# A change to a kernel

A Trainium2 kernel in raw Bass. Each change is traced through the code before it is run; then its result is given, and at the end why.

## The inputs

From the reference program:

~~~python
D_MODEL = 1024
BATCH = 1
SEQ = 256
DEPTH = 2
DEC_BATCH = 1
DEC_SEQ = 64
PAST_LEN = 256
CHUNK = 64
EPS = 1e-6
F32 = jnp.float32
D_RNN = 512
RNN_BLOCKS = 8
RNN_BLOCK = D_RNN // RNN_BLOCKS
CONV_W = 4
LRU_C = 8.0
D_POOL = 512
POOL_WINDOWS = (2, 4, 8, 16)
POOL_GROUPS = 4
POOL_GROUP = D_POOL // POOL_GROUPS
POOL_HIST = 15
N_HEADS = 8
HEAD_DIM = 64
ROT_DIM = HEAD_DIM // 4
ROPE_THETA = 500000.0
D_ATT = N_HEADS * 2 * HEAD_DIM
Q_BLOCK = 128
N_BRANCH = 3
IN_COLS = 2 * D_RNN + D_POOL + 3 * D_ATT + N_BRANCH * D_MODEL
PEER_HEADS = 8
D_KEY = 256
N_KEYS = 128
N_EXPERTS = N_KEYS * N_KEYS
PEER_TOPK = 16
PEER_BLOCK = 256
kernel_name = 'hybrid_rglru_pool_diffattn_peer_stream_step'
~~~

The reference program's inputs, by name, type and shape:

~~~text
x_prompt: float32 [1, 256, 1024]
x_sample: float32 [1, 64, 1024]
cache_k: float32 [2, 1, 256, 8, 2, 64]
cache_v: float32 [2, 1, 256, 8, 128]
state_conv: float32 [2, 1, 3, 512]
state_lru: float32 [2, 1, 512]
state_pool: float32 [2, 1, 15, 512]
norm1_g: float32 [2, 1024]
w_in: float32 [2, 1024, 7680]
conv_w: float32 [2, 4, 512]
conv_b: float32 [2, 512]
lru_wa: float32 [2, 8, 64, 64]
lru_ba: float32 [2, 512]
lru_wx: float32 [2, 8, 64, 64]
lru_bx: float32 [2, 512]
lru_L: float32 [2, 512]
pool_w: float32 [2, 4, 128, 128]
pool_scale: float32 [2, 512]
lam_q1: float32 [2, 64]
lam_k1: float32 [2, 64]
lam_q2: float32 [2, 64]
lam_k2: float32 [2, 64]
subln_g: float32 [2, 128]
proj_a: float32 [2, 512, 1024]
proj_b: float32 [2, 512, 1024]
proj_c: float32 [2, 1024, 1024]
w_out: float32 [2, 1024, 1024]
norm2_g: float32 [2, 1024]
peer_wq: float32 [2, 1024, 2048]
peer_subkeys: float32 [2, 2, 128, 128]
peer_u: float32 [2, 16384, 1024]
peer_v: float32 [2, 16384, 1024]
final_g: float32 [1024]
~~~

## The kernel

This version passes the check below. Parts that the changes do not touch are left out, as marked.

~~~python
from contextlib import ExitStack
import numpy as np
import concourse.bass as bass
from concourse import mybir
F32 = mybir.dt.float32
U32 = mybir.dt.uint32
ALU = mybir.AluOpType
ACT = mybir.ActivationFunctionType
AX_X = mybir.AxisListType.X
P = 128
DEPTH, D_MODEL, SEQ, DEC_SEQ, PAST = 2, 1024, 256, 64, 256
TOK = SEQ + DEC_SEQ
TILES = 3
TOKD = TILES * P
KC = D_MODEL // P
D_RNN = D_POOL = 512
RC = D_RNN // P
CONV_W, POOL_HIST, CHUNK = 4, 15, 64
HEADS, HD = 8, 64
HW = 2 * HD
ROT = HD // 8
N_BRANCH = 3
COL_Q = 2 * D_RNN + D_POOL
COL_G = COL_Q + 3 * HEADS * HW
PH, NK, TOPK = 8, 128, 16
N_EXPERTS = NK * NK
EPS = 1e-6
LRU_C = 8.0
FAR = -1e30
LOW = -3e38
SCALE = HD ** -0.5
CONV_HIST = CONV_W - 1
XA_S = CONV_HIST + SEQ
XA_W = XA_S + CONV_HIST + DEC_SEQ
XC_W = XA_W - CONV_HIST
XQ_S = POOL_HIST + SEQ
XQ_W = XQ_S + POOL_HIST + DEC_SEQ
ROW = dict(conv_state=0, pool_state=3, lru_state=18, conv_w=19, conv_b=23, lru_ba=24, lru_bx=25,
           lru_L=26, pool_scale=27)
NROW = 28
ST_CP, ST_PP, ST_CS, ST_PS, ST_LP, ST_LS = 0, 3, 18, 21, 36, 37
UNIT = 256
SLOTS = 5
HB = D_RNN // UNIT
GB = D_MODEL // UNIT
GROUP = 4
RING = 12
ROW_UV = 2 * D_MODEL
EARLY = PH
PICKS_T = (TOPK, TOPK, TOPK // 2)
FIRST_LATE = PH * TOPK
PICKS = PH * sum(PICKS_T)
GROUPS = PICKS // GROUP
LATE_PICKS = PICKS_T[1] + PICKS_T[2]
UNITS = 3 * PH
RING_USES = [(PICKS - r + RING - 1) // RING for r in range(RING)]
N_DG = 8
FF_UNITS = ((0, 0), (0, 1), (2, 0), (2, 1), (1, 0), (1, 1))
FF_SLOT = (3, 4, 0, 1, 2, 3)
FF_NTH = (0, 0, 0, 0, 0, 1)
FF_USES = [1, 1, 1, 2, 1]
OUT_USES = [1, 1, 1, 1, 0]
Q_SLOT = (4, 3)
Q_USES = [0, 0, 0, PH // 2, PH // 2]
SLOT_USES = [FF_USES[i] + GB + OUT_USES[i] + Q_USES[i] for i in range(SLOTS)]
BEFORE_Q = [FF_USES[i] + GB + OUT_USES[i] for i in range(SLOTS)]
Q_BLOCKS = 2 * PH + 2
Q_BLOCK = [0, 2] + [2 * h + 2 for h in range(2, PH)]
Q_REST = 4
TURNS = 2
class Signal:
    def __init__(self, sem, per_layer, unit=1, start=0):
        self.sem, self.per_layer, self.unit, self.start = sem, per_layer, unit, start
    def at(self, l, n):
        return self.sem, (l * self.per_layer + n) * self.unit + self.start
def build(nc, x_prompt, x_sample, cache_k, cache_v, state_conv, state_lru, state_pool,
# ... lines 77 to 83 left out
    with ctx:
        def sb(name, shape, dt=F32):
            return ctx.enter_context(nc.sbuf_tensor(name, shape, dt))
        started = []
        def signal(name, per_layer, unit=1, start=0):
            s = Signal(ctx.enter_context(nc.semaphore(name)), per_layer, unit, start)
            if start:
                started.append(s)
            return s
        def landing(name, per_layer):
            return signal(name, per_layer, 16)
        def parts(name, size):
            t = sb(name, [P, size])
            used = [0]
            def cut(*shape, at=None):
                n = int(np.prod(shape))
                a = used[0] if at is None else at
                assert a + n <= size, (name, a, n)
                used[0] = a + n
                v = t[:, a:a + n]
                names = "abc"[:len(shape)]
                if len(shape) > 1:
                    v = v.rearrange(f"p ({' '.join(names)}) -> p {' '.join(names)}",
                                    **{names[i]: shape[i] for i in range(len(shape))})
                return v
            return cut
        X = sb("X", [P, TILES, D_MODEL])
        HT = sb("HT", [P, KC, TOKD])
        GC = sb("GC", [P, ROW_UV])
        G = GC[:, 0:D_MODEL]
        cut = parts("YT_HN", (4 + 4 + 8) * TOK)
        YT = cut(16, TOK)
        HN = cut(TILES, D_MODEL, at=0)
        DG = cut(N_DG, P)
        STG = cut(2, NK)
        STG2 = cut(2, NK)
        CAND = cut(TOPK, TOPK)
        CAND2 = cut(TOPK, TOPK)
        W = sb("W", [P, SLOTS, KC, UNIT])
        cut = parts("WQ_SALL", 2 * KC * 3 * HW)
        WQKV = cut(2, KC * 3 * HW)
        WQKV = [WQKV[:, i, :].rearrange("p (c n) -> p c n", c=KC) for i in range(2)]
        SALL = cut(TILES, 2 * PH, NK, at=0)
        cut = parts("MIX_RINGS", 8 * ROW_UV)
        MIX = cut(8, ROW_UV)
        UV = [MIX[:, i, :] for i in range(2, 8)] + [GC[:, :]] + [MIX[:, i, :] for i in range(2)]\
            + [W[:, i].rearrange("p c n -> p (c n)") for i in range(3)]
        UV_FREE = 6
        XA = cut(RC, XA_W, at=0)
        XC = cut(RC, XC_W)
        RG = cut(RC, XC_W)
        IG = cut(RC, XC_W)
        DEC = cut(RC, XC_W)
        XQ = cut(RC, XQ_W)
        S1 = cut(RC, XQ_W)
        S2 = cut(RC, XQ_W)
        OALL = cut(TILES, HEADS, HW)
        ZH = cut(2, TILES * 3 * HW)
        ZH = [ZH[:, i, :].rearrange("p (t n) -> p t n", t=TILES) for i in range(2)]
        SUMS = [(S1, S2)[c % 2][:, c, :] for c in range(RC)]
        POOL_PARTS = ((POOL_HIST, SEQ, 0), (XQ_S + POOL_HIST, DEC_SEQ, SEQ))
        MT = cut(KC, TOKD, at=0)
        cut(TILES * HEADS * HW)
        SG = cut(2, N_BRANCH, TOK)
        MTMP = cut(TOK)
        QT = cut(2, TOKD, at=0)
        KT = cut(2 * PAST + P)
        PR = [cut(2, P), cut(2, 2 * P), cut(2, PAST + DEC_SEQ)]
        PC = [cut(P), cut(2 * P), cut(3 * P)]
        PTA = cut(3 * P)
        PTB = cut(3 * P)
        SQ = cut(TILES, HW)
        rows = cut(D_RNN, at=10672)
        SKR = cut(2, NK)
        LAMV = cut(4, HD)
        POOLW = cut(RC, P)
        PT = sb("PT", [P, RC, NROW])
        nsp = sb("nsp", [P, RC])
        spt = sb("spt", [P, 3, RC])
        SKT = sb("SKT", [P, 2, NK])
        BDA = sb("BDA", [P, RC, P])
        BDX = sb("BDX", [P, RC, P])
        SO = sb("SO", [P, RC, P])
        SOT = sb("SOT", [P, D_RNN])
        LD = sb("LD", [P, 2])
        LE = sb("LE", [P, 2])
        neg_lam = sb("neg_lam", [P, 1])
        LCON = sb("LCON", [P, 3])
        SUBG = sb("SUBG", [P, 1])
        QS = sb("QS", [P, 2, TOKD])
# ... lines 174 to 177 left out
        ROTT = sb("ROTT", [P, TILES, 2, ROT])
        PINV = sb("PINV", [P, 4, TOK])
# ... lines 180 to 184 left out
        CKV = GC[:, D_MODEL:ROW_UV].rearrange("p (i a t e) -> p i a t e", i=2, a=2, t=2)
        CK = [CKV[:, i, 0] for i in range(2)]
        CV = [CKV[:, i, 1] for i in range(2)]
        HOT = sb("HOT", [P, 2, TOPK * TOPK])
# ... lines 189 to 193 left out
        MX = sb("MX", [P, 2, TOPK])
        IX = sb("IX", [P, 2, TOPK], U32)
        IXF = sb("IXF", [P, 2, TOPK])
        BS = sb("BS", [P, TOPK])
        BC = sb("BC", [P, TOPK], U32)
        CI = sb("CI", [P, 2, TOPK], U32)
        CIF = sb("CIF", [P, 2, TOPK])
        I12 = sb("I12", [P, 2, TOPK])
        IDF = sb("IDF", [P, TOPK])
        IDX = sb("IDX", [P, 2, TOPK], U32)
        BSM = sb("BSM", [P, TOPK])
        GEX = sb("GEX", [P, 2, TOPK])
        GSM = sb("GSM", [P, 2])
        GRC = sb("GRC", [P, 1])
        GATE = sb("GATE", [P, TOPK])
        AV = sb("AV", [P, GROUP])
        GV = sb("GV", [P, GROUP])
        WV = sb("WV", [P, GROUP])
        ps = ctx.enter_context(nc.psum_tensor("ps", [P, 8 * 512], F32))
        def bank(i, a=0, b=512):
            return ps[:, i * 512 + a:i * 512 + b]
# ... lines 215 to 219 left out
        w_in_slot = [landing(f"w_in_slot{i}", SLOT_USES[i]) for i in range(SLOTS)]
        w_used = [signal(f"w_used{i}", SLOT_USES[i], start=1) for i in range(SLOTS)]
# ... lines 222 to 257 left out
        kv_stored = signal("kv_stored", HEADS, start=1)
# ... lines 259 to 276 left out
        yt_ps = signal("yt_ps", HEADS)
# ... lines 278 to 284 left out
        x_done = signal("x_done", 2)
        xo_ps = signal("xo_ps", GB * TILES)
        xo_ev = signal("xo_ev", GB * TILES)
        pq_ps = signal("pq_ps", Q_BLOCKS)
        pq_ev = signal("pq_ev", Q_BLOCKS, start=2)
        sc_ps = signal("sc_ps", Q_BLOCKS)
        sc_ev = signal("sc_ev", Q_BLOCKS, start=2)
# ... lines 292 to 303 left out
        def xo_bank(n):
            return 6 + n % 2 if n < 2 * GB else n - 2 * GB
        def bcast(row):
            return row.partition_broadcast(P)
        def small_loads(l):
            def row(name, n=1):
                return rows[ROW[name]:ROW[name] + n, :]
            def diag(t, half):
                a = half * HD
                return t[a:a + HD, :, a:a + HD]
            def blocks(w, half):
                return w[l].rearrange("(c two) i j -> two i c j", two=2)[half]
# ... lines 316 to 338 left out
        NSMALL = 21
# ... lines 340 to 342 left out
        def _(sp):
# ... lines 344 to 348 left out
            def unit(l, slot, n, srcs):
                sp.wait_ge(*w_used[slot].at(l, n))
                at = 0
                for k, src in enumerate(srcs):
                    c = src.shape[0] // P
                    i = sp.dma_start(W[:, slot, at:at + c, :], src.rearrange("(c p) n -> p c n", p=P))
                    at += c
                    i.then_inc(w_in_slot[slot].sem, 16)
            with sp.Fori(0, DEPTH) as l:
                def ff_unit(u):
                    kind, j = FF_UNITS[u]
                    unit(l, FF_SLOT[u], FF_NTH[u],
                         [w_in[l, :, kind * D_RNN + j * UNIT:kind * D_RNN + (j + 1) * UNIT]])
# ... lines 362 to 388 left out
                with sp.Fori(0, GB) as i:
                    for b in range(N_BRANCH):
                        sp.wait_ge(*w_used[b].at(l, i + FF_USES[b]))
                        sp.dma_start(W[:, b, :, :],
                                     w_in[l, :, bass.ds(COL_G + b * D_MODEL + i * UNIT, UNIT)]
                                     .rearrange("(c p) n -> p c n", p=P)).then_inc(w_in_slot[b].sem, 16)
                    sp.wait_ge(*w_used[3].at(l, i + FF_USES[3]))
                    sp.dma_start(W[:, 3, 0:RC, :], proj_a[l, :, bass.ds(i * UNIT, UNIT)]
                                 .rearrange("(c p) n -> p c n", p=P)).then_inc(projab_in.sem, 16)
                    sp.dma_start(W[:, 3, RC:2 * RC, :], proj_b[l, :, bass.ds(i * UNIT, UNIT)]
                                 .rearrange("(c p) n -> p c n", p=P)).then_inc(w_in_slot[3].sem, 16)
                    sp.wait_ge(*w_used[4].at(l, i + FF_USES[4]))
                    sp.dma_start(W[:, 4, :, :], proj_c[l, :, bass.ds(i * UNIT, UNIT)]
                                 .rearrange("(c p) n -> p c n", p=P)).then_inc(w_in_slot[4].sem, 16)
                for u in range(GB):
                    unit(l, u, GB + FF_USES[u], [w_out[l, :, u * UNIT:(u + 1) * UNIT]])
                for h in range(PH):
                    slot = Q_SLOT[h % 2]
                    sp.wait_ge(*w_used[slot].at(l, BEFORE_Q[slot] + h // 2))
                    sp.dma_start(W[:, slot, :, :], peer_wq[l, :, h * UNIT:(h + 1) * UNIT]
                                 .rearrange("(c p) n -> p c n", p=P)).then_inc(w_in_slot[slot].sem, 16)
            sp.wait_ge(*layer_done.at(DEPTH, 0))
            sp.dma_start(G, bcast(final_g)).then_inc(gain_in.sem, 16)
            sp.wait_ge(y_ready.sem, 1)
# ... lines 413 to 416 left out
        def _(pool):
# ... lines 418 to 430 left out
            pool.iota(iota16[:, :], [[1, TOPK]], base=0, channel_multiplier=0,
                      allow_small_or_imprecise_dtypes=True).then_inc(setup.sem, 1)
            for n, base in enumerate((0, CHUNK, -CHUNK)):
                pool.affine_select(out=twins[:, :], in_=twins[:, :], compare_op=ALU.not_equal, fill=1.0,
# ... lines 435 to 465 left out
            def gathers(l, unit, half, first, picks, at):
                pool.wait_ge(*idx_ready.at(l, unit + 1))
                for j in range(picks):
                    r = (at + j) % RING
                    if isinstance(first, int) and first + j == UV_FREE:
                        pool.wait_ge(*hn_ready.at(l, 2 * TILES))
                        pool.wait_ge(*xo_ps.at(l, GB * TILES))
                    pool.wait_ge(*uv_free.at(l, first + (j + 1 - RING)))
                    pool.nop(nofuse=True)
                    pool.indirect_dma_start(UV[r], None, table,
                                            bass.IndirectOffsetOnAxis(IDX[:, half, j:j + 1], 0))\
                        .then_inc(uv_in[r].sem, 16)
            with pool.Fori(0, DEPTH) as l:
# ... lines 479 to 482 left out
                for dst, at, n in ((conv_prompt[l, 0], ST_CP, CONV_HIST), (pool_prompt[l, 0], ST_PP, POOL_HIST),
                                   (conv_sample[l, 0], ST_CS, CONV_HIST), (pool_sample[l, 0], ST_PS, POOL_HIST),
                                   (lru_prompt[l], ST_LP, 1), (lru_sample[l], ST_LS, 1)):
                    pool.dma_start(dst, SOT[at:at + n, :]).then_inc(so_out.sem, 16)
                for h in range(PH):
                    gathers(l, h, h % 2, h * TOPK, TOPK, h * TOPK)
# ... lines 489 to 497 left out
        def _(pe):
            pe.wait_ge(setup.sem, 13)
            def norm_turn(l, n, tiles):
                for t in tiles:
                    pe.wait_ge(*hn_ready.at(l, n * TILES + t + 1))
                    for a in range(TURNS):
                        done = (n * TILES + t) * TURNS + a
                        if done >= 2:
                            pe.wait_ge(*nt_ev.at(l, done - 1))
                        for c in range(KC // TURNS):
                            i = pe.transpose(bank(2 + a, c * P, (c + 1) * P),
                                             HN[:, t, (a * KC // TURNS + c) * P:(a * KC // TURNS + c + 1) * P],
                                             ident[:, :])
                        i.then_inc(nt_ps.sem, 1)
# ... lines 512 to 527 left out
            def gate(l, g, k, b):
                dc = g * 2 + k
                pe.wait_ge(*sg_ev.at(l, dc * N_BRANCH + (b + 1 - N_BRANCH)))
                if k == 0:
                    pe.wait_ge(*w_in_slot[b].at(l, g + FF_USES[b] + 1))
                for c in range(KC):
                    i = pe.matmul(bank(b, 0, TOK), W[:, b, c, k * P:(k + 1) * P], HT[:, c, 0:TOK],
                                  start=c == 0, stop=c == KC - 1)
                i.then_inc(gate_ps.sem, 1)
                if k == 1:
                    pe.drain().then_inc(w_used[b].sem, 1)
# ... lines 539 to 617 left out
            def experts(l, t, first, picks, at):
                for j in range(picks):
                    pe.wait_ge(*dg_ready.at(l, first + (j + 1)))
                    v = UV[(at + j) % RING][:, D_MODEL:ROW_UV]
                    for k in range(2):
                        i = pe.matmul(bank(2 * t + k), DG[:, (at + j) % N_DG, :], v[:, k * 512:(k + 1) * 512],
                                      start=False, stop=False, skip_group_check=True)
                    i.then_inc(uv_free.sem, 1)
            with pe.Fori(0, DEPTH) as l:
                norm_turn(l, 0, range(TILES))
                pe.wait_ge(*nt_ev.at(l, TILES * TURNS))
                def ff(u):
                    pe.wait_ge(*w_in_slot[FF_SLOT[u]].at(l, FF_NTH[u] + 1))
                    for k in range(2):
                        n = 2 * u + k
                        if n >= 2:
                            pe.wait_ge(*ff_ev.at(l, n - 1))
                        for c in range(KC):
                            i = pe.matmul(bank(4 + n % 2, 0, TOK), W[:, FF_SLOT[u], c, k * P:(k + 1) * P],
                                          HT[:, c, 0:TOK], start=c == 0, stop=c == KC - 1)
                        i.then_inc(ff_ps.sem, 1)
                    pe.drain().then_inc(w_used[FF_SLOT[u]].sem, 1)
# ... lines 640 to 684 left out
                for hh in range(HEADS):
                    if hh >= 2:
                        pe.wait_ge(*yt_ev.at(l, hh - 1))
                    for t in range(TILES):
                        i = pe.transpose(bank(6 + hh % 2, t * P, (t + 1) * P), OALL[:, t, hh, :], ident[:, :])
                    i.then_inc(yt_ps.sem, 1)
                pe.wait_ge(*yt_ev.at(l, HEADS))
                pe.nop(nofuse=True)
                def merge(g, last):
                    for b in range(N_BRANCH):
                        gate(l, g, 1, b)
                    branches(l, g, 0)
                    if not last:
                        for b in range(N_BRANCH):
                            gate(l, g + 1, 0, b)
                    branches(l, g, 1)
                with pe.Fori(0, GB - 1) as g:
                    merge(g, False)
                merge(GB - 1, True)
                def output(t):
                    for u in range(GB):
                        n = t * GB + u
                        if t == 0:
                            pe.wait_ge(*w_in_slot[u].at(l, BEFORE_Q[u]))
                        if 2 <= n < 2 * GB:
                            pe.wait_ge(*xo_ev.at(l, n - 1))
                        for c in range(KC):
                            i = pe.matmul(bank(xo_bank(n), 0, UNIT), MT[:, c, t * P:(t + 1) * P], W[:, u, c, :],
                                          start=c == 0, stop=c == KC - 1)
                        i.then_inc(xo_ps.sem, 1)
                        if t == TILES - 1:
                            pe.drain().then_inc(w_used[u].sem, 1)
                def queries(n, k, slot, tiles, free):
                    a, b = tiles[0] * P, (tiles[-1] + 1) * P
                    pe.wait_ge(*pq_ev.at(l, n + (k - 1)))
                    for c in range(KC):
                        i = pe.matmul(bank(4 + k, 0, b - a), W[:, slot, c, k * P:(k + 1) * P], HT[:, c, a:b],
                                      start=c == 0, stop=c == KC - 1)
                    i.then_inc(pq_ps.sem, 1)
                    if free:
                        pe.drain().then_inc(w_used[slot].sem, 1)
                def key_scores(n, tiles):
                    for k in range(2):
                        pe.wait_ge(*pq_ev.at(l, n + (k + 1)))
                        pe.wait_ge(*sc_ev.at(l, n + (k - 1)))
                        for t in range(len(tiles)):
                            i = pe.matmul(bank(6 + k, t * P, (t + 1) * P), QS[:, k, t * P:(t + 1) * P],
                                          SKT[:, k, :], start=True, stop=True)
                        i.then_inc(sc_ps.sem, 1)
                pe.wait_ge(*mt_ready.at(l, 1))
                output(0)
                output(1)
                norm_turn(l, 1, [0])
                pe.wait_ge(*nt_ev.at(l, (TILES + 1) * TURNS))
                pe.wait_ge(*xo_ev.at(l, 2 * GB))
                pe.wait_ge(*w_in_slot[Q_SLOT[0]].at(l, BEFORE_Q[Q_SLOT[0]] + 1))
                for k in range(2):
                    queries(0, k, Q_SLOT[0], [0], False)
                key_scores(0, [0])
                output(2)
                pe.wait_ge(*xo_ev.at(l, GB * TILES))
                norm_turn(l, 1, [1, 2])
                pe.wait_ge(*nt_ev.at(l, 2 * TILES * TURNS))
                def head_queries(h):
                    slot, n = Q_SLOT[h % 2], Q_BLOCK[h]
                    pe.wait_ge(*w_in_slot[slot].at(l, BEFORE_Q[slot] + h // 2 + 1))
                    for k in range(2):
                        queries(n, k, slot, range(TILES), k == 1)
                    key_scores(n, range(TILES))
                head_queries(1)
                for k in range(2):
                    queries(Q_REST, k, Q_SLOT[0], [1, 2], k == 1)
                key_scores(Q_REST, [1, 2])
                head_queries(2)
                pe.wait_ge(*acc_clear.at(l, 1))
                for h in range(PH):
                    ahead, n = h + 3, 2 * h + 8
                    slot = Q_SLOT[ahead % 2]
                    for g in range(TOPK // GROUP):
                        at = h * TOPK + g * GROUP
                        experts(l, 0, at, GROUP, at)
                        if ahead < PH:
                            if g == 0:
                                pe.wait_ge(*w_in_slot[slot].at(l, BEFORE_Q[slot] + ahead // 2 + 1))
                            if g < 2:
                                queries(n, g, slot, range(TILES), g == 1)
                            if g == 2:
                                key_scores(n, range(TILES))
                pe.wait_ge(*acc_clear.at(l, 3))
                pe.nop(nofuse=True)
                with pe.Fori(0, PH) as h:
# ... lines 776 to 781 left out
        def _(act):
            act.wait_ge(setup.sem, 13)
            act.wait_ge(loaded_x.sem, 4 * 16)
            def squares(tiles):
                for t in tiles:
                    act.activation(HN[:, t, :], X[:, t, :], ACT.Square, accum_out=ss[:, t:t + 1])
                    act.drain()
                    act.activation(sd[:, t:t + 1], ss[:, t:t + 1], ACT.Sqrt, bias=eps_c[:, :], scale=1.0 / D_MODEL)\
                        .then_inc(sq_done.sem, 1)
            def turned(l, n, tiles):
                for t in tiles:
                    for a in range(TURNS):
                        act.wait_ge(*nt_ps.at(l, (n * TILES + t) * TURNS + a + 1))
                        act.activation(HT[:, a * KC // TURNS:(a + 1) * KC // TURNS, t * P:(t + 1) * P],
                                       bank(2 + a).rearrange("p (c k) -> p c k", k=P), ACT.Copy)\
                            .then_inc(nt_ev.sem, 1)
            def z_out(l, g, par, tiles):
                h = g * 2 + par
                for t in tiles:
                    if t == 0 and not (isinstance(g, int) and g == 0):
                        act.wait_ge(*att_done.at(l, g * 2 + (par - 1)))
                        act.wait_ge(*kv_stored.at(l, g * 2 + (par - 1)))
                    act.wait_ge(*z_ps.at(l, h * TILES + t + 1))
                    act.activation(ZH[par][:, t, :], bank((par * TILES + t) % 2, 0, 3 * HW), ACT.Copy)\
                        .then_inc(z_ev.sem, 1)
# ... lines 807 to 826 left out
            def exponents(l, unit, half):
                act.wait_ge(*best_ready.at(l, unit + 1))
                act.activation(GEX[:, half, :], BSM[:, :], ACT.Exp, accum_out=GSM[:, half:half + 1])\
                    .then_inc(gex_ready.sem, 1)
            def weights(l, t, group, first, at):
                act.wait_ge(*av_ready.at(l, group + 1))
                act.activation(GV[:, :], AV[:, :], ACT.Gelu).then_inc(gv_ready.sem, 1)
                act.wait_ge(*wv_ready.at(l, group + 1))
                for j in range(GROUP):
                    act.wait_ge(*uv_free.at(l, first + (j + 1 - N_DG)))
                    act.activation(DG[:, (at + j) % N_DG, :], (twins if t == 2 else ident)[:, :], ACT.Copy,
                                   scale=WV[:, j:j + 1]).then_inc(dg_ready.sem, 1)
            squares([0, 1])
            with act.Fori(0, DEPTH) as l:
# ... lines 841 to 895 left out
                act.activation(rso[:, :, :], sso[:, :, :], ACT.Sqrt, bias=eps_c[:, :], scale=1.0 / HW)\
                    .then_inc(sso_root.sem, 1)
                def gates(dc, k):
                    act.wait_ge(*m_ev.at(l, dc - 1))
                    for b in range(N_BRANCH):
                        act.wait_ge(*gate_ps.at(l, dc * N_BRANCH + b + 1))
                        act.activation(SG[:, k, b, :], bank(b, 0, TOK), ACT.Sigmoid).then_inc(sg_ev.sem, 1)
                gates(0, 0)
                for hh in range(HEADS):
                    act.wait_ge(*yt_ps.at(l, hh + 1))
                    act.activation(YT[:, 2 * RC + hh, :], bank(6 + hh % 2, 0, TOK), ACT.Copy, scale=SUBG[:, 0:1])\
                        .then_inc(yt_ev.sem, 1)
# ... lines 908 to 911 left out
                gates(2 * GB - 1, 1)
                def queries(n, k, tiles):
                    act.wait_ge(*pq_ps.at(l, n + (k + 1)))
                    act.activation(QS[:, k, 0:len(tiles) * P], bank(4 + k, 0, len(tiles) * P), ACT.Copy)\
                        .then_inc(pq_ev.sem, 1)
                def key_scores(n, row, tiles):
                    for k in range(2):
                        act.wait_ge(*sc_ps.at(l, n + (k + 1)))
                        to = SALL[:, tiles[0]:tiles[-1] + 1, bass.ds(row + k, 1), :]
                        act.activation(to.rearrange("p t a k -> p t (a k)"),
                                       bank(6 + k, 0, len(tiles) * P).rearrange("p (t k) -> p t k", t=len(tiles)),
                                       ACT.Copy).then_inc(sc_ev.sem, 1)
                for t in range(2):
                    act.wait_ge(*xo_ev.at(l, (t + 1) * GB))
                    squares([t])
                turned(l, 1, [0])
                for k in range(2):
                    queries(0, k, [0])
                key_scores(0, 0, [0])
                exponents(l, 0, 0)
                act.wait_ge(*xo_ev.at(l, TILES * GB))
                squares([2])
                turned(l, 1, [1, 2])
                for n, row, tiles in ((Q_BLOCK[1], 2, range(TILES)), (Q_REST, 0, [1, 2]),
                                      (Q_BLOCK[2], 4, range(TILES))):
                    for k in range(2):
                        queries(n, k, tiles)
                    key_scores(n, row, tiles)
                exponents(l, 1, 1)
                for h in range(PH):
                    ahead, n = h + 3, 2 * h + 8
                    for g in range(TOPK // GROUP):
                        at = h * TOPK + g * GROUP
                        weights(l, 0, at // GROUP, at, at)
                        if ahead < PH:
                            if 1 <= g < 3:
                                queries(n, g - 1, range(TILES))
                            if g == 3:
                                key_scores(n, ahead * 2, range(TILES))
                    exponents(l, h + 2, h % 2)
                def late_unit(h, i):
                    for g in range(PICKS_T[1 + i] // GROUP):
                        off = i * TOPK + g * GROUP
                        weights(l, 1 + i, h * (LATE_PICKS // GROUP) + (FIRST_LATE + off) // GROUP,
                                h * LATE_PICKS + (FIRST_LATE + off), FIRST_LATE + off)
# ... lines 957 to 970 left out
        def _(dve):
            dve.wait_ge(setup.sem, 13)
            dve.wait_ge(loaded_x.sem, 4 * 16)
            def fence():
                dve.drain()
            def normed(l, n, t):
                dve.wait_ge(*sq_done.at(l, n * TILES + t + 1))
                dve.reciprocal(rstd[:, t:t + 1], sd[:, t:t + 1])
                fence()
                dve.wait_ge(*gain_in.at(l, n + 1))
                dve.scalar_tensor_tensor(out=HN[:, t, :], in0=X[:, t, :], scalar=rstd[:, t:t + 1],
                                         in1=G, op0=ALU.mult, op1=ALU.mult).then_inc(hn_ready.sem, 1)
# ... lines 983 to 1025 left out
            def lists(t, h):
                return SALL[:, t, 2 * h:2 * h + 2, :] if isinstance(h, int) else SALL[:, t, bass.ds(h * 2, 2), :]
            def best_keys(t, h):
                dve.tensor_copy(STG, lists(t, h))
                fence()
                for a in range(2):
                    dve.max(out=MX[:, a, 0:8], in_=STG[:, a, :])
                fence()
                for a in range(2):
                    dve.match_replace(out=STG2[:, a, :], in_to_replace=MX[:, a, 0:8], in_values=STG[:, a, :],
                                      imm_value=LOW)
                    dve.max_index(out=IX[:, a, 0:8], in_max=MX[:, a, 0:8], in_values=STG[:, a, :])
                fence()
            def candidates():
                for a in range(2):
                    dve.max(out=MX[:, a, 8:16], in_=STG2[:, a, :])
                fence()
                for a in range(2):
                    dve.max_index(out=IX[:, a, 8:16], in_max=MX[:, a, 8:16], in_values=STG2[:, a, :])
                dve.tensor_tensor(CAND, MX[:, 0, :].unsqueeze(2).to_broadcast([P, TOPK, TOPK]),
                                  MX[:, 1, :].unsqueeze(1).to_broadcast([P, TOPK, TOPK]), ALU.add)
                fence()
                dve.max(out=BS[:, 0:8], in_=CAND.rearrange("p a b -> p (a b)"))
                dve.tensor_copy(IXF[:, :, :], IX[:, :, :])
                fence()
            def best_pairs(l, unit):
                flat, flat2 = (x.rearrange("p a b -> p (a b)") for x in (CAND, CAND2))
                dve.match_replace(out=flat2, in_to_replace=BS[:, 0:8], in_values=flat, imm_value=LOW)
                dve.max_index(out=BC[:, 0:8], in_max=BS[:, 0:8], in_values=flat)
                fence()
                dve.max(out=BS[:, 8:16], in_=flat2)
                fence()
                dve.max_index(out=BC[:, 8:16], in_max=BS[:, 8:16], in_values=flat2)
                if not isinstance(unit, int) or unit >= 1:
                    dve.wait_ge(*gex_ready.at(l, unit))
                dve.tensor_scalar(BSM[:, :], BS[:, :], BS[:, 0:1], None, ALU.subtract)\
                    .then_inc(best_ready.sem, 1)
                fence()
            def indices(t, half):
                dve.tensor_scalar(CI[:, 0, :], BC[:, :], 4, None, ALU.logical_shift_right)
                dve.tensor_scalar(CI[:, 1, :], BC[:, :], TOPK - 1, None, ALU.bitwise_and)
                fence()
                dve.tensor_copy(CIF[:, :, :], CI[:, :, :])
                fence()
                hot = [HOT[:, a, :].rearrange("p (k j) -> p k j", k=TOPK) for a in range(2)]
                for a in range(2):
                    dve.tensor_tensor(hot[a], CIF[:, a, :].unsqueeze(2).to_broadcast([P, TOPK, TOPK]),
                                      iota16[:, :].unsqueeze(1).to_broadcast([P, TOPK, TOPK]), ALU.is_equal)
                fence()
                for a in range(2):
                    dve.tensor_tensor(hot[a], hot[a], IXF[:, a, :].unsqueeze(1).to_broadcast([P, TOPK, TOPK]),
                                      ALU.mult)
                fence()
                for a in range(2):
                    dve.tensor_reduce(I12[:, a, :], hot[a], AX_X, ALU.add)
                fence()
                dve.scalar_tensor_tensor(out=IDF[:, :], in0=I12[:, 0, :], scalar=float(NK), in1=I12[:, 1, :],
                                         op0=ALU.mult, op1=ALU.add)
                fence()
                if t < 2:
                    dve.tensor_scalar(IDX[:, half, :], IDF[:, :], LCON[:, 2:3], None, ALU.add)
                else:
                    for i in range(2):
                        r = slice(i * CHUNK, (i + 1) * CHUNK)
                        dve.tensor_scalar(IDX[r, half, 0:8], IDF[r, i * 8:(i + 1) * 8], LCON[r, 2:3], None, ALU.add)
                dve.drain().then_inc(idx_ready.sem, 1)
            def gates(l, unit, half):
                dve.wait_ge(*gex_ready.at(l, unit + 1))
                dve.reciprocal(GRC[:, :], GSM[:, half:half + 1])
                fence()
                dve.tensor_scalar(GATE[:, :], GEX[:, half, :], GRC[:, :], None, ALU.mult)
                fence()
            def dots(l, t, use, at):
                for j in range(GROUP):
                    r, n = (at + j) % RING, (at + j) // RING
                    dve.wait_ge(*uv_in[r].at(l, use + (n + 1)))
                    u = UV[r][:, 0:D_MODEL]
                    dve.tensor_tensor_reduce(u, u, HN[:, t, :], 1.0, 0.0, ALU.mult, ALU.add, AV[:, j:j + 1])
                dve.drain().then_inc(av_ready.sem, 1)
            def weigh(l, t, g, group):
                dve.wait_ge(*gv_ready.at(l, group + 1))
                a = g * GROUP
                if t < 2:
                    dve.tensor_tensor(WV[:, :], GV[:, :], GATE[:, a:a + GROUP], ALU.mult)
                else:
                    for i in range(2):
                        r = slice(i * CHUNK, (i + 1) * CHUNK)
                        dve.tensor_tensor(WV[r, :], GV[r, :], GATE[r, i * 8 + a:i * 8 + a + GROUP], ALU.mult)
                dve.drain().then_inc(wv_ready.sem, 1)
            def early_unit(l, h):
                t, hh = (0, h + 2) if h + 2 < PH else (h + 3 - PH, 0)
                gates(l, h, h % 2)
                for g in range(TOPK // GROUP):
                    at = h * TOPK + g * GROUP
                    dots(l, 0, 0, at)
                    if g == 0:
                        dve.wait_ge(*sc_ev.at(l, Q_BLOCK[hh] + 2 if t == 0 else Q_BLOCKS))
                        best_keys(t, hh)
                    elif g == 1:
                        candidates()
                    elif g == 2:
                        best_pairs(l, h + 2)
                    else:
                        indices(t, h % 2)
                    weigh(l, 0, g, at // GROUP)
# ... lines 1131 to 1147 left out
            def clear(t):
                dve.memset(ps[:, D_MODEL * t:D_MODEL * (t + 1)], 0.0).then_inc(acc_clear.sem, 1)
            def add_experts(l, t, picks):
                dve.wait_ge(*uv_free.at(l, picks))
                dve.tensor_tensor(X[:, t, :], X[:, t, :], ps[:, D_MODEL * t:D_MODEL * (t + 1)], ALU.add)
            with dve.Fori(0, DEPTH) as l:
# ... lines 1154 to 1169 left out
                L = PT[:, :, ROW["lru_L"]]
# ... lines 1171 to 1281 left out
                        dve.tensor_tensor(m, MTMP, SG[:, k, 2, :], ALU.add).then_inc(m_ev.sem, 1)
                fence()
                dve.tensor_copy(MT[:, :, TOK:TOKD], MT[:, :, SEQ:TOK]).then_inc(mt_ready.sem, 1)
                def output(t):
                    for u in range(GB):
                        n = t * GB + u
                        dve.wait_ge(*xo_ps.at(l, n + 1))
                        x = X[:, t, u * UNIT:(u + 1) * UNIT]
                        dve.tensor_tensor(x, x, bank(xo_bank(n), 0, UNIT), ALU.add).then_inc(xo_ev.sem, 1)
                output(0)
                output(1)
                normed(l, 1, 0)
                normed(l, 1, 1)
                fence()
                dve.wait_ge(*sc_ev.at(l, 2))
                best_keys(0, 0)
                candidates()
                best_pairs(l, 0)
                indices(0, 0)
                output(2)
                normed(l, 1, 2)
                clear(0)
                dve.wait_ge(*sc_ev.at(l, Q_BLOCK[1] + 2))
                best_keys(0, 1)
                candidates()
                best_pairs(l, 1)
                indices(0, 1)
                clear(1)
                for h in range(PH):
                    early_unit(l, h)
                    if h + 2 == PH:
                        clear(2)
# ... lines 1314 to 1326 left out
_INS = ['x_prompt', 'x_sample', 'cache_k', 'cache_v', 'state_conv', 'state_lru', 'state_pool',
# ... lines 1328 to 1331 left out
_OUTS = [(1, 256, 1024), (1, 64, 1024),
         (2, 1, 256, 8, 2, 64), (2, 1, 256, 8, 128), (2, 1, 3, 512), (2, 1, 512), (2, 1, 15, 512),
         (2, 1, 64, 8, 2, 64), (2, 1, 64, 8, 128), (2, 1, 3, 512), (2, 1, 512), (2, 1, 15, 512)]
def constants():
    pos = np.concatenate([np.arange(SEQ), PAST + np.arange(DEC_SEQ), PAST + np.arange(DEC_SEQ)])
    inv = np.float32(500000.0) ** (-np.arange(ROT, dtype=np.float32) / np.float32(ROT))
    ang = pos.astype(np.float32)[:, None] * inv.astype(np.float32)[None, :]
    rot = np.stack([np.cos(ang), np.sin(ang)], axis=1).astype(np.float32).reshape(TILES, P, 2, ROT)
    t = np.concatenate([np.arange(SEQ), PAST + np.arange(DEC_SEQ)])
    counts = np.stack([np.minimum(t + 1, w) for w in (2, 4, 8, 16)])
    pool_inv = (1.0 / counts).astype(np.float32)
    lam = [0.8 - 0.6 * np.exp(-0.3 * l) for l in range(DEPTH)]
    lc = np.array([[x, 1.0 - x, l * N_EXPERTS] for l, x in enumerate(lam)], np.float32)
    return {"rot_table": rot, "pool_inv": pool_inv, "layer_consts": lc}
def kernel(**inputs):
# ... lines 1347 to 1353 left out
    for name, a in [(n, inputs[n]) for n in _INS] + list(constants().items()) + list(rows.items()):
        a = _np.ascontiguousarray(a)
        arrays[f"in_{name}_dram"] = a
        args.append(nc.dram_tensor(f"in_{name}_dram", a.shape, _mybir.dt.from_np(a.dtype), kind="ExternalInput").ap())
    for i, shape in enumerate(_OUTS):
        args.append(nc.dram_tensor(f"out_{i}_dram", shape, _mybir.dt.float32, kind="ExternalOutput").ap())
# ... lines 1360 to 1363 left out
~~~

## The check

Each version is built for the chip and then run in the instruction-level simulator with its race detector on. The run must end, and the outputs must be finite and agree with the reference within bounds. A version can fail by a data race, a semaphore race, a deadlock, NaN or inf, wrong values, a read of memory that it has not written, or a refusal by the build. The simulator fills memory that was never written with NaN and refuses most reads of bytes that still belong to an earlier tile.

## Change 1, to the kernel above

~~~diff
--- before.py
+++ after.py
@@ -60,13 +60,11 @@
 FF_NTH = (0, 0, 0, 0, 0, 1)
 FF_USES = [1, 1, 1, 2, 1]
 OUT_USES = [1, 1, 1, 1, 0]
-Q_SLOT = (4, 3)
-Q_USES = [0, 0, 0, PH // 2, PH // 2]
+Q_USES = [0, 0, 0, PH - 3, 1]
 SLOT_USES = [FF_USES[i] + GB + OUT_USES[i] + Q_USES[i] for i in range(SLOTS)]
 BEFORE_Q = [FF_USES[i] + GB + OUT_USES[i] for i in range(SLOTS)]
 Q_BLOCKS = 2 * PH + 2
-Q_BLOCK = [0, 2] + [2 * h + 2 for h in range(2, PH)]
-Q_REST = 4
+Q_REST = 2 * PH
 TURNS = 2
 class Signal:
     def __init__(self, sem, per_layer, unit=1, start=0):
@@ -126,9 +124,9 @@
         SALL = cut(TILES, 2 * PH, NK, at=0)
         cut = parts("MIX_RINGS", 8 * ROW_UV)
         MIX = cut(8, ROW_UV)
-        UV = [MIX[:, i, :] for i in range(2, 8)] + [GC[:, :]] + [MIX[:, i, :] for i in range(2)]\
-            + [W[:, i].rearrange("p c n -> p (c n)") for i in range(3)]
-        UV_FREE = 6
+        UV = [MIX[:, i, :] for i in range(2, 6)] + [MIX[:, i, :] for i in range(2)]\
+            + [W[:, i].rearrange("p c n -> p (c n)") for i in range(3)] + [GC[:, :]] + [MIX[:, i, :] for i in (6, 7)]
+        WQ12 = [MIX[:, i, :].rearrange("p (c n) -> p c n", c=KC) for i in (6, 7)]
         XA = cut(RC, XA_W, at=0)
         XC = cut(RC, XC_W)
         RG = cut(RC, XC_W)
@@ -285,6 +283,7 @@
         x_done = signal("x_done", 2)
         xo_ps = signal("xo_ps", GB * TILES)
         xo_ev = signal("xo_ev", GB * TILES)
+        wq12_in = [landing(f"wq{i}_in", 1) for i in (1, 2)]
         pq_ps = signal("pq_ps", Q_BLOCKS)
         pq_ev = signal("pq_ev", Q_BLOCKS, start=2)
         sc_ps = signal("sc_ps", Q_BLOCKS)
@@ -402,11 +401,21 @@
                                  .rearrange("(c p) n -> p c n", p=P)).then_inc(w_in_slot[4].sem, 16)
                 for u in range(GB):
                     unit(l, u, GB + FF_USES[u], [w_out[l, :, u * UNIT:(u + 1) * UNIT]])
-                for h in range(PH):
-                    slot = Q_SLOT[h % 2]
-                    sp.wait_ge(*w_used[slot].at(l, BEFORE_Q[slot] + h // 2))
-                    sp.dma_start(W[:, slot, :, :], peer_wq[l, :, h * UNIT:(h + 1) * UNIT]
-                                 .rearrange("(c p) n -> p c n", p=P)).then_inc(w_in_slot[slot].sem, 16)
+                def query_weights(dst, h):
+                    return sp.dma_start(dst, peer_wq[l, :, h * UNIT:(h + 1) * UNIT].rearrange("(c p) n -> p c n", p=P))
+                sp.wait_ge(*yt_ps.at(l, HEADS))
+                sp.nop(nofuse=True)
+                sp.wait_ge(*kv_stored.at(l, HEADS))
+                sp.nop(nofuse=True)
+                for i in range(2):
+                    query_weights(WQ12[i], i + 1).then_inc(wq12_in[i].sem, 16)
+                sp.wait_ge(*w_used[4].at(l, BEFORE_Q[4]))
+                sp.nop(nofuse=True)
+                query_weights(W[:, 4, :, :], 0).then_inc(w_in_slot[4].sem, 16)
+                for h in range(3, PH):
+                    sp.wait_ge(*w_used[3].at(l, BEFORE_Q[3] + h - 3))
+                    sp.nop(nofuse=True)
+                    query_weights(W[:, 3, :, :], h).then_inc(w_in_slot[3].sem, 16)
             sp.wait_ge(*layer_done.at(DEPTH, 0))
             sp.dma_start(G, bcast(final_g)).then_inc(gain_in.sem, 16)
             sp.wait_ge(y_ready.sem, 1)
@@ -467,9 +476,12 @@
                 pool.wait_ge(*idx_ready.at(l, unit + 1))
                 for j in range(picks):
                     r = (at + j) % RING
-                    if isinstance(first, int) and first + j == UV_FREE:
+                    if isinstance(first, int) and first + j == 4:
+                        pool.wait_ge(*xo_ps.at(l, GB * TILES))
+                    if isinstance(first, int) and first + j == 9:
                         pool.wait_ge(*hn_ready.at(l, 2 * TILES))
-                        pool.wait_ge(*xo_ps.at(l, GB * TILES))
+                    if isinstance(first, int) and first + j in (10, 11):
+                        pool.wait_ge(*pq_ps.at(l, 2 * (first + j - 8)))
                     pool.wait_ge(*uv_free.at(l, first + (j + 1 - RING)))
                     pool.nop(nofuse=True)
                     pool.indirect_dma_start(UV[r], None, table,
@@ -701,8 +713,8 @@
                 with pe.Fori(0, GB - 1) as g:
                     merge(g, False)
                 merge(GB - 1, True)
-                def output(t):
-                    for u in range(GB):
+                def output(t, units):
+                    for u in units:
                         n = t * GB + u
                         if t == 0:
                             pe.wait_ge(*w_in_slot[u].at(l, BEFORE_Q[u]))
@@ -714,15 +726,13 @@
                         i.then_inc(xo_ps.sem, 1)
                         if t == TILES - 1:
                             pe.drain().then_inc(w_used[u].sem, 1)
-                def queries(n, k, slot, tiles, free):
+                def queries(n, k, weights, tiles):
                     a, b = tiles[0] * P, (tiles[-1] + 1) * P
                     pe.wait_ge(*pq_ev.at(l, n + (k - 1)))
                     for c in range(KC):
-                        i = pe.matmul(bank(4 + k, 0, b - a), W[:, slot, c, k * P:(k + 1) * P], HT[:, c, a:b],
+                        i = pe.matmul(bank(4 + k, 0, b - a), weights[:, c, k * P:(k + 1) * P], HT[:, c, a:b],
                                       start=c == 0, stop=c == KC - 1)
                     i.then_inc(pq_ps.sem, 1)
-                    if free:
-                        pe.drain().then_inc(w_used[slot].sem, 1)
                 def key_scores(n, tiles):
                     for k in range(2):
                         pe.wait_ge(*pq_ev.at(l, n + (k + 1)))
@@ -732,44 +742,58 @@
                                           SKT[:, k, :], start=True, stop=True)
                         i.then_inc(sc_ps.sem, 1)
                 pe.wait_ge(*mt_ready.at(l, 1))
-                output(0)
-                output(1)
+                output(0, range(GB))
+                output(1, range(2))
                 norm_turn(l, 1, [0])
+                output(1, [2])
                 pe.wait_ge(*nt_ev.at(l, (TILES + 1) * TURNS))
+                pe.wait_ge(*w_in_slot[4].at(l, BEFORE_Q[4] + 1))
+                for k in range(2):
+                    queries(0, k, W[:, 4], [0])
+                output(1, [3])
                 pe.wait_ge(*xo_ev.at(l, 2 * GB))
-                pe.wait_ge(*w_in_slot[Q_SLOT[0]].at(l, BEFORE_Q[Q_SLOT[0]] + 1))
-                for k in range(2):
-                    queries(0, k, Q_SLOT[0], [0], False)
                 key_scores(0, [0])
-                output(2)
+                output(2, range(GB))
                 pe.wait_ge(*xo_ev.at(l, GB * TILES))
                 norm_turn(l, 1, [1, 2])
                 pe.wait_ge(*nt_ev.at(l, 2 * TILES * TURNS))
-                def head_queries(h):
-                    slot, n = Q_SLOT[h % 2], Q_BLOCK[h]
-                    pe.wait_ge(*w_in_slot[slot].at(l, BEFORE_Q[slot] + h // 2 + 1))
+                def head12(h):
+                    pe.wait_ge(*wq12_in[h - 1].at(l, 1))
                     for k in range(2):
-                        queries(n, k, slot, range(TILES), k == 1)
-                    key_scores(n, range(TILES))
-                head_queries(1)
-                for k in range(2):
-                    queries(Q_REST, k, Q_SLOT[0], [1, 2], k == 1)
-                key_scores(Q_REST, [1, 2])
-                head_queries(2)
+                        queries(2 * h, k, WQ12[h - 1], range(TILES))
+                    key_scores(2 * h, range(TILES))
+                def head_queries(h, k):
+                    if k == 0:
+                        pe.wait_ge(*w_in_slot[3].at(l, BEFORE_Q[3] + h - 2))
+                    queries(2 * h, k, W[:, 3], range(TILES))
+                    if k == 1:
+                        pe.drain().then_inc(w_used[3].sem, 1)
+                head12(1)
                 pe.wait_ge(*acc_clear.at(l, 1))
-                for h in range(PH):
-                    ahead, n = h + 3, 2 * h + 8
-                    slot = Q_SLOT[ahead % 2]
+                experts(l, 0, 0, GROUP, 0)
+                head12(2)
+                experts(l, 0, GROUP, 2 * GROUP, GROUP)
+                head_queries(3, 0)
+                experts(l, 0, 3 * GROUP, GROUP, 3 * GROUP)
+                head_queries(3, 1)
+                key_scores(6, range(TILES))
+                for h in range(1, PH):
+                    ahead = h + 3
                     for g in range(TOPK // GROUP):
                         at = h * TOPK + g * GROUP
                         experts(l, 0, at, GROUP, at)
                         if ahead < PH:
-                            if g == 0:
-                                pe.wait_ge(*w_in_slot[slot].at(l, BEFORE_Q[slot] + ahead // 2 + 1))
                             if g < 2:
-                                queries(n, g, slot, range(TILES), g == 1)
+                                head_queries(ahead, g)
                             if g == 2:
-                                key_scores(n, range(TILES))
+                                key_scores(2 * ahead, range(TILES))
+                        if ahead == PH:
+                            if g < 2:
+                                queries(Q_REST, g, W[:, 4], [1, 2])
+                            if g == 1:
+                                pe.drain().then_inc(w_used[4].sem, 1)
+                            if g == 2:
+                                key_scores(Q_REST, [1, 2])
                 pe.wait_ge(*acc_clear.at(l, 3))
                 pe.nop(nofuse=True)
                 with pe.Fori(0, PH) as h:
@@ -921,33 +945,44 @@
                         act.activation(to.rearrange("p t a k -> p t (a k)"),
                                        bank(6 + k, 0, len(tiles) * P).rearrange("p (t k) -> p t k", t=len(tiles)),
                                        ACT.Copy).then_inc(sc_ev.sem, 1)
-                for t in range(2):
-                    act.wait_ge(*xo_ev.at(l, (t + 1) * GB))
-                    squares([t])
+                act.wait_ge(*xo_ev.at(l, GB))
+                squares([0])
                 turned(l, 1, [0])
                 for k in range(2):
                     queries(0, k, [0])
                 key_scores(0, 0, [0])
+                act.wait_ge(*xo_ev.at(l, 2 * GB))
+                squares([1])
                 exponents(l, 0, 0)
                 act.wait_ge(*xo_ev.at(l, TILES * GB))
                 squares([2])
                 turned(l, 1, [1, 2])
-                for n, row, tiles in ((Q_BLOCK[1], 2, range(TILES)), (Q_REST, 0, [1, 2]),
-                                      (Q_BLOCK[2], 4, range(TILES))):
-                    for k in range(2):
-                        queries(n, k, tiles)
-                    key_scores(n, row, tiles)
+                for k in range(2):
+                    queries(2, k, range(TILES))
+                key_scores(2, 2, range(TILES))
+                weights(l, 0, 0, 0, 0)
+                for k in range(2):
+                    queries(4, k, range(TILES))
+                key_scores(4, 4, range(TILES))
                 exponents(l, 1, 1)
-                for h in range(PH):
-                    ahead, n = h + 3, 2 * h + 8
+                for g in range(1, 3):
+                    weights(l, 0, g, g * GROUP, g * GROUP)
+                queries(6, 0, range(TILES))
+                weights(l, 0, 3, 3 * GROUP, 3 * GROUP)
+                queries(6, 1, range(TILES))
+                key_scores(6, 6, range(TILES))
+                exponents(l, 2, 0)
+                for h in range(1, PH):
+                    ahead = h + 3
+                    n, row, tiles = (2 * ahead, 2 * ahead, range(TILES)) if ahead < PH else (Q_REST, 0, [1, 2])
                     for g in range(TOPK // GROUP):
                         at = h * TOPK + g * GROUP
                         weights(l, 0, at // GROUP, at, at)
-                        if ahead < PH:
+                        if ahead <= PH:
                             if 1 <= g < 3:
-                                queries(n, g - 1, range(TILES))
+                                queries(n, g - 1, tiles)
                             if g == 3:
-                                key_scores(n, ahead * 2, range(TILES))
+                                key_scores(n, row, tiles)
                     exponents(l, h + 2, h % 2)
                 def late_unit(h, i):
                     for g in range(PICKS_T[1 + i] // GROUP):
@@ -1119,7 +1154,7 @@
                     at = h * TOPK + g * GROUP
                     dots(l, 0, 0, at)
                     if g == 0:
-                        dve.wait_ge(*sc_ev.at(l, Q_BLOCK[hh] + 2 if t == 0 else Q_BLOCKS))
+                        dve.wait_ge(*sc_ev.at(l, 2 * hh + 2 if t == 0 else Q_BLOCKS))
                         best_keys(t, hh)
                     elif g == 1:
                         candidates()
@@ -1282,32 +1317,47 @@
                         dve.tensor_tensor(m, MTMP, SG[:, k, 2, :], ALU.add).then_inc(m_ev.sem, 1)
                 fence()
                 dve.tensor_copy(MT[:, :, TOK:TOKD], MT[:, :, SEQ:TOK]).then_inc(mt_ready.sem, 1)
-                def output(t):
-                    for u in range(GB):
+                def output(t, units):
+                    for u in units:
                         n = t * GB + u
                         dve.wait_ge(*xo_ps.at(l, n + 1))
                         x = X[:, t, u * UNIT:(u + 1) * UNIT]
                         dve.tensor_tensor(x, x, bank(xo_bank(n), 0, UNIT), ALU.add).then_inc(xo_ev.sem, 1)
-                output(0)
-                output(1)
+                output(0, range(GB))
+                output(1, [0])
                 normed(l, 1, 0)
-                normed(l, 1, 1)
+                output(1, range(1, GB))
                 fence()
                 dve.wait_ge(*sc_ev.at(l, 2))
                 best_keys(0, 0)
                 candidates()
                 best_pairs(l, 0)
                 indices(0, 0)
-                output(2)
+                output(2, range(GB))
+                normed(l, 1, 1)
                 normed(l, 1, 2)
                 clear(0)
-                dve.wait_ge(*sc_ev.at(l, Q_BLOCK[1] + 2))
+                gates(l, 0, 0)
+                dots(l, 0, 0, 0)
+                dve.wait_ge(*sc_ev.at(l, 4))
+                weigh(l, 0, 0, 0)
                 best_keys(0, 1)
                 candidates()
                 best_pairs(l, 1)
                 indices(0, 1)
+                dots(l, 0, 0, GROUP)
+                weigh(l, 0, 1, 1)
                 clear(1)
-                for h in range(PH):
+                dots(l, 0, 0, 2 * GROUP)
+                weigh(l, 0, 2, 2)
+                dve.wait_ge(*sc_ev.at(l, 6))
+                best_keys(0, 2)
+                candidates()
+                dots(l, 0, 0, 3 * GROUP)
+                weigh(l, 0, 3, 3)
+                best_pairs(l, 2)
+                indices(0, 0)
+                for h in range(1, PH):
                     early_unit(l, h)
                     if h + 2 == PH:
                         clear(2)
~~~

### Trace

1. Hunks in order.
 - Constants: Q_USES becomes [0,0,0,5,1], Q_REST becomes 16; Q_SLOT and Q_BLOCK go.
 - UV ring reordered: 0-3 = MIX[2..5], 4-5 = MIX[0..1], 6-8 = W[0..2], 9 = GC, 10-11 = MIX[6..7]. WQ12 is a new view of MIX[6], MIX[7].
 - Two landing semaphores, wq12_in.
 - SP: heads 1, 2 into WQ12, head 0 into W[4], heads 3-7 into W[3].
 - Pool: gates at picks 4, 9, 10, 11.
 - PE: output split, head 0 between output units, h=0 unrolled, head 0's tiles 1, 2 at h=5.
 - ACT: same reordering; squares([1]) later.
 - DVE: normed(1,0) earlier, normed(1,1) later, unit 0 unrolled, sc_ev indices 2*hh+2.

2. MIX layout in floats. XA takes 4*326 = 1304; XC to DEC take 4*1292, to 6472; XQ, S1, S2 take 3*1400, to 10672. OALL covers 10672-13744 and ZH 13744-16048. MT is 0-3072, SG 6144-8064, MTMP to 8384. Starting at 10672, rows, SKR, LAMV and POOLW end at 12208. MIX[6] begins at 12288, so WQ12 (12288-16384) overlaps only OALL's tail and ZH. The view c n with c=8 gives n=256, which matches the DMA.

3. Can WQ12 loading destroy live OALL or ZH? SP waits `yt_ps.at(l, HEADS)`, posted by the last OALL transpose; PE matmuls complete in order, as the Trainium skill's TensorE page says. ZH's compute readers feed OALL and precede it. The DMA readers of ZH are covered by `kv_stored.at(l, HEADS)`, value 8l+9 including the start of 1. z_out reuses a buffer at h-1 stored heads, so the full count means all eight. The incrementing line is left out; its per_layer of HEADS fits. SP reaches these waits after the w_out loads, which already need the merges finished, so they add no visible cycle.

4. When may gathers overwrite each slot? Picks 0-3 (MIX[2..5], old SG, MTMP, OALL head) follow idx_ready 1, which comes after DVE consumed SG and after mt_ready. Pick 4 waits xo_ps 12; that covers MT in MIX[0..1] and W[0..2] for picks 6-8, since output(2) is the last reader. Pick 9 (GC) waits hn_ready 6, the last read of G by normed(1,2). Pick 10 waits pq_ps 2*(10-8)=4: head 0 gives 2, head 1 gives 4. Pick 11 waits 6, head 2. Both WQ12 reads are covered. Unit 0 carries integer first=0, so the tests fire there, and Pool order covers later units.

5. Slot counts. Slot 3: BEFORE_Q = 2+4+1 = 7, plus 5 = 12. SP for h=3 waits w_used[3] 7, h=7 waits 11; PE waits w_in_slot[3] at 7+h-2: 8 for h=3, 12 for h=7. Drains post five times. Slot 4: 1+4+0 = 5, plus 1 = 6; PE waits 6, and the one drain is at h=5, g=1. The next layer's first slot 4 load waits for all six, so head 0's weights survive until the Q_REST matmuls. Each wq12_in gets one DMA per layer, reissued only after PE's next yt_ps; no mixed increments.

6. Block numbering. PE issue order of n: 0, 2, 4, 6, then 2*ahead = 8..14 for h=1..4, then 16 at h=5. Total 18 = Q_BLOCKS. The ACT order is identical. DVE waits: head 1 at 4, head 2 at 6, early_unit h=1 (hh=3) at 8, h=5 (hh=7) at 16, h=6 (t=1, hh=0) at 18. Q_REST scores reach ACT at h=5, g=3, before that last wait.

7. Does the first stretch deadlock? PE issues n=0..5; n=5 needs xo_ev 4. norm_turn(1,[0]) needs hn_ready 4; DVE reaches normed(1,0) after xo_ev 5, and ACT squares([0]) needs only xo_ev 4. Output n=6 needs xo_ev 5, which is posted. Queries of head 0 need nt_ev 8, which ACT posts next. n=7 needs xo_ev 6, which DVE's add of n=5 posts. Scores then wait xo_ev 8. Banks: n=4..7 use 6, 7; transposes 2, 3; queries 4, 5; scores 6, 7 after xo_ev 8; output(2) uses 0-3 after nt_ev 8. ACT squares([1]) waits xo_ev 8 and writes HN tile 1, whose YT alias was read before mt_ready.

8. Unit 0. DVE gates(0) needs gex_ready 1; ACT exponents(0) needs best_ready 1, posted before output(2). dots(0) needs picks 0-3 only. DVE waits sc_ev 4; PE head12(1) and ACT key_scores(2) precede weights(0) on ACT, so it comes. weigh(0) meets gv_ready 1 and ACT then posts dg. PE experts(0..3) runs, then head12(2) reaches pq_ps 6 and releases pick 11.
 ACT's exponents(1,1) needs best_ready 2, posted by DVE before dots(4). ACT then does weights 1 and 2, matching PE's eight experts; PE's head_queries(3,0) matches queries(6,0). DVE waits sc_ev 6 after weigh(2); ACT already posted it. best_pairs(2) needs gex_ready 2, already posted; exponents(2,0) follows best_ready 3, and GEX half 0 was consumed by gates(0). No cycle.

9. Could IDX half 0 be rewritten too soon by indices(0,0) for unit 2? dots for picks 0-15 have waited on every uv_in of unit 0, so those gathers have landed. WV reuse: weigh(g+1) waits a gv_ready that ACT posts only after its scaled copies of WV were issued, and PE's dg chain is the same per group.

10. PSUM clears. clear(0), banks 0-1, follows DVE's own xo reads; experts wait acc_clear 1. clear(1), banks 2-3, follows DVE's sc_ev 4, which ACT posts after all of turned(1,[1,2]). clear(2), banks 4-5, follows early_unit(6), which waited sc_ev 18, hence ACT's last query read. Zero seeds are safe whatever has_written holds, as the Trainium skill's PSUM page states for a zero seed.

11. Next layer. Ring slots 6, 7 (W[0], W[1]) now see last picks 318 and 319 of 320, while the old W slots ended at 311. The guard on reloading W[0..2] and GC is left out in part; a full-layer count would cover it, a partial one would not. No guess is made. RING_USES goes by ring index and is unchanged. Two more semaphores and no new SBUF tensor are added.

12. All printed orders close. The riskiest new access is the WQ12 load over OALL and ZH, closed by `sp.wait_ge(*yt_ps.at(l, HEADS))` with the kv_stored wait, and its overwriting is closed by the pq_ps waits. Remaining doubt lies in the unseen layer-end guard. The forecast is a pass.

Verdict before the run: it passes the check (chance of passing: 80 in 100).

### Result

The version passed the check. It also gave the right result on a Trainium2 chip.

## Why change 1 passed

A near version failed with a data race:

~~~text
PsumBankConflict: PSUM bank conflict (core 0): PE WRITE(ps) and the earlier DVE READ(ps) both use PSUM bank 6, partitions 0-31, and nothing orders them: the earlier instruction is DVE instruction #363 and engine PE is only synchronized with DVE instructions through #362.
Prior Instruction I-6443 : DVE TensorTensor wait:S[xo_ps]>=R[DVE_tmp_6440] out=[dt.float32@X_set+1536:[[3072, 128], [1, 256]]] in=[dt.float32@X_set+1536:[[3072, 128], [1, 256]], dt.float32@ps_set+3072:[[4096, 128], [1, 256]]] op=AluOpType.add  update:S[xo_ev]++1
[cut]
~~~

From that version to this one:

~~~diff
--- before.py
+++ after.py
@@ -405,11 +405,15 @@
                     return sp.dma_start(dst, peer_wq[l, :, h * UNIT:(h + 1) * UNIT].rearrange("(c p) n -> p c n", p=P))
                 sp.wait_ge(*yt_ps.at(l, HEADS))
+                sp.nop(nofuse=True)
                 sp.wait_ge(*kv_stored.at(l, HEADS))
+                sp.nop(nofuse=True)
                 for i in range(2):
                     query_weights(WQ12[i], i + 1).then_inc(wq12_in[i].sem, 16)
                 sp.wait_ge(*w_used[4].at(l, BEFORE_Q[4]))
+                sp.nop(nofuse=True)
                 query_weights(W[:, 4, :, :], 0).then_inc(w_in_slot[4].sem, 16)
                 for h in range(3, PH):
                     sp.wait_ge(*w_used[3].at(l, BEFORE_Q[3] + h - 3))
+                    sp.nop(nofuse=True)
                     query_weights(W[:, 3, :, :], h).then_inc(w_in_slot[3].sem, 16)
             sp.wait_ge(*layer_done.at(DEPTH, 0))
@@ -747,7 +751,7 @@
                 for k in range(2):
                     queries(0, k, W[:, 4], [0])
-                pe.wait_ge(*xo_ev.at(l, 2 * GB - 2))
+                output(1, [3])
+                pe.wait_ge(*xo_ev.at(l, 2 * GB))
                 key_scores(0, [0])
-                output(1, [3])
                 output(2, range(GB))
                 pe.wait_ge(*xo_ev.at(l, GB * TILES))
~~~

The tightest place is banks 6 and 7, shared by tile 1's output products and head 0's key scores. `xo_bank(n)` puts n=6 in bank 6 and n=7 in bank 7, and `key_scores(0, [0])` writes `bank(6 + k, ...)`. Each DVE add raises `xo_ev` by one, so n=6's read is done at 7 and n=7's at 8. `pe.wait_ge(*xo_ev.at(l, 2 * GB))` asks for 8 and covers both.

The near version asked for `2 * GB - 2`, that is 6, which covers the adds only up to n=5. Its message fits exactly: `X_set+1536` is tile 1, u=2, so n=6, and `ps_set+3072` is bank 6. DVE #363 is that read, and PE was ordered only through #362. The PE write is not named; it is likely the k=0 matmul of the key scores, since the `pq_ev` waits order PE behind ACT, not behind this add.

The rule is the message's, and the Trainium skill's PSUM page agrees: two engines on one bank and quadrant must be ordered.

Moving `output(1, [3])` ahead of the scores also closes a likely second conflict (not run): n=7's matmul would have written bank 7 while ACT might still read the k=1 scores there, with no `sc_ev` wait between.

The trace in hindsight. The forecast was right. Step 7 decided it: n=4 to 7 use banks 6 and 7, and "scores then wait xo_ev 8" is the wait that the near version lacked. Recounted: DVE posts 4 for tile 0, 5 after n=4, and 8 after n=7, as step 7 implies. Step 12 ranked the `WQ12` load as riskiest; its waits hold too, but the near run broke at the bank 6 wait. Step 11 left the layer-end guard on reloading `W[0..2]` and `GC` open because its lines are partly left out, and step 3 relied on an unseen `kv_stored` increment. The passing simulator run reports no race or deadlock from either, and the chip run gave the right result.

To carry over. When PE work is interleaved over PSUM banks shared by two stages, find the last reader of each bank about to be written and check that the awaited count covers that reader itself, not just the reader before it.
